# A change to a kernel

A Trainium2 kernel in raw Bass for eight cores. Each change is traced through the code before it is run; then its result is given, and at the end why.

## The inputs

From the reference program:

~~~python
D_MODEL = 1024
BATCH = 8
SEQ = 2048
DEPTH = 1
DEC_BATCH = 128
DEC_SEQ = 8
PAST_LEN = 16384
MIX_WIDTH = D_MODEL
A_WIDTH = MIX_WIDTH // 2
B_WIDTH = MIX_WIDTH - A_WIDTH
H_A = 4
DK_A = A_WIDTH // H_A
DV_A = A_WIDTH // H_A
H_B = 4
DK_B = B_WIDTH // H_B
DV_B = B_WIDTH // H_B
IN_WIDTH = 4 * A_WIDTH + 4 * B_WIDTH
D_FF = 2816
CONV_W = 3
CHUNK = 64
ROPE_BASE = 10000.0
EPS = 1e-6
F32 = jnp.float32
def setup_inputs(seed: int = 0) -> dict:
    key = jax.random.key(seed)
    ks = jax.random.split(key, 20)
    nrm = jax.random.normal
    return {
        "x_prompt": nrm(ks[0], (BATCH, SEQ, D_MODEL), F32),
        "x_sample": nrm(ks[1], (DEC_BATCH, DEC_SEQ, D_MODEL), F32),
        "state_hgrn": 0.3 * nrm(ks[2], (DEPTH, DEC_BATCH, H_A, DK_A, DV_A), F32),
        "state_ret": 0.3 * nrm(ks[3], (DEPTH, DEC_BATCH, H_B, DK_B, DV_B), F32),
        "state_conv": nrm(ks[4], (DEPTH, DEC_BATCH, CONV_W - 1, 2 * D_FF), F32),
        "w_norm1": 1.0 + 0.02 * nrm(ks[5], (DEPTH, D_MODEL), F32),
        "w_in": nrm(ks[6], (DEPTH, D_MODEL, IN_WIDTH), F32) * D_MODEL ** -0.5,
        "hgrn_lb": 0.1 * nrm(ks[7], (DEPTH + 1, A_WIDTH), F32),
        "hgrn_norm_w": 1.0 + 0.02 * nrm(ks[8], (DEPTH, DV_A), F32),
        "ret_norm_w": 1.0 + 0.02 * nrm(ks[9], (DEPTH, DV_B), F32),
        "w_out": nrm(ks[10], (DEPTH, MIX_WIDTH, D_MODEL), F32) * MIX_WIDTH ** -0.5,
        "w_norm2": 1.0 + 0.02 * nrm(ks[11], (DEPTH, D_MODEL), F32),
        "w_ffn_in": nrm(ks[12], (DEPTH, D_MODEL, 2 * D_FF), F32) * D_MODEL ** -0.5,
        "conv_w": nrm(ks[13], (DEPTH, CONV_W, 2 * D_FF), F32) * CONV_W ** -0.5,
        "conv_b": 0.02 * nrm(ks[14], (DEPTH, 2 * D_FF), F32),
        "w_ffn_out": nrm(ks[15], (DEPTH, D_FF, D_MODEL), F32) * D_FF ** -0.5,
        "w_norm_f": 1.0 + 0.02 * nrm(ks[16], (D_MODEL,), F32),
    }
~~~

## The kernel

This version passes the check below. Parts that the changes do not touch are left out, as marked.

~~~python
import contextlib
import numpy as np
import ml_dtypes
import concourse.bass as bass
import concourse.mybir as mybir
from concourse.bass_utils import run_bass_kernel_spmd
F32 = mybir.dt.float32
BF16 = mybir.dt.bfloat16
AF = mybir.ActivationFunctionType
ALU = mybir.AluOpType
AX = mybir.AxisListType
EPS = 1e-6
NT = 17
# ... lines 14 to 28 left out
class Own:
    def __init__(self, sem):
        self.sem, self.n = sem, 0
    def mark(self, ins):
        ins.then_inc(self.sem, 1)
        self.n += 1
        return self.n
def build_program():
# ... lines 37 to 41 left out
    x_d = din("x", [NT * 128, 1024])
# ... lines 43 to 52 left out
    wnf_d = din("wnf", [128, 1024])
    rope_d = din("rope", [NT, 128, 192])
    cbf_d = din("cbf", [128, 388], BF16)
    idf_d = din("idf", [128, 128])
    y_d = dout("y", [NT * 128, 1024])
# ... lines 58 to 62 left out
    x1_d = nc.dram_tensor("x1s", [NT, 128, 1024], F32).ap()
# ... lines 64 to 66 left out
    X = [mem.alloc("X", [128, 1024], F32) for _ in range(4)]
# ... lines 68 to 72 left out
    st = mem.alloc("st", [128, 16], F32)
# ... lines 74 to 81 left out
    S = nc.alloc_sbuf_tensor_at("S", [128, 8, 128], F32, offset=s_off)
    wnf = nc.alloc_sbuf_tensor_at("wnf", [128, 1024], F32, offset=s_off)
# ... lines 84 to 109 left out
    actT = mem.alloc("actT", [128, 22, 512], BF16)
# ... lines 111 to 141 left out
    Wfo = mem.alloc("Wfo", [128, 22, 1024], BF16)
    mem.off = max(r2_end, mem.off)
    xj = mem.alloc("xj", [128, 1024], BF16)
# ... lines 145 to 170 left out
    PS = nc.alloc_psum_tensor("ps", [128, 4096], F32)
    PSb16 = PS[:].bitcast(BF16)
    def bank(i):
        return PS[:, i * 512:(i + 1) * 512]
# ... lines 175 to 242 left out
    def dbank(ti, hf):
        return S0 + (2 * ti + hf) % 3
    XS2 = (2, 3, 0)
    with contextlib.ExitStack() as stack:
        def sem(name):
            return stack.enter_context(nc.semaphore(name))
# ... lines 249 to 252 left out
        l_wout, l_wnf = sem("l_wout"), sem("l_wnf")
        l_wfi = [sem("l_wfi%d" % i) for i in range(10)]
        l_wfo = [sem("l_wfo%d" % i) for i in range(6)]
        l_sin, o_sin = [sem("l_sin%d" % i) for i in range(2)], [sem("o_sin%d" % i) for i in range(2)]
        l_sc, o_sc = [sem("l_sc%d" % i) for i in range(2)], [sem("o_sc%d" % i) for i in range(2)]
        o_x1 = [sem("o_x1_%d" % i) for i in range(4)]
        o_h2, l_h2, o_s, o_nc = sem("o_h2"), sem("l_h2"), sem("o_s"), sem("o_nc")
        l_r = [sem("l_r%d" % i) for i in range(3)]
        o_y = [sem("o_y%d" % i) for i in range(3)]
        own_a, own_d, own_p = sem("own_a"), sem("own_d"), sem("own_p")
        p_init, d_cst, a_cst = sem("p_init"), sem("d_cst"), sem("a_cst")
        a_sq, p_rs, a_xn, t_xn, d_hT = sem("a_sq"), sem("p_rs"), sem("a_xn"), sem("t_xn"), sem("d_hT")
        t_f, t_q, t_rk, t_va, t_vb, t_ga, t_gb = (sem("t_f"), sem("t_q"), sem("t_rk"), sem("t_va"), sem("t_vb"),
                                                  sem("t_ga"), sem("t_gb"))
        a_th, a_ff, a_kk, d_qT, d_kT, d_rope, p_rp = (sem("a_th"), sem("a_ff"), sem("a_kk"), sem("d_qT"), sem("d_kT"),
                                                      sem("d_rope"), sem("p_rp"))
        t_kT, t_qk, a_ktok, a_qk = sem("t_kT"), sem("t_qk"), sem("a_ktok"), sem("a_qk")
        a_va, a_vb, a_ga, a_gb = sem("a_va"), sem("a_vb"), sem("a_ga"), sem("a_gb")
        t_rq, t_q32, d_q32 = sem("t_rq"), sem("t_q32"), sem("d_q32")
        t_sc, d_scm = sem("t_sc"), sem("d_scm")
        t_o, t_u, d_S, p_S, p_Sb = sem("t_o"), sem("t_u"), sem("d_S"), sem("p_S"), sem("p_Sb")
        d_sm = sem("d_sm")
        a_osq, d_mv, p_mv, p_nm, a_on, d_og = (sem("a_osq"), sem("d_mv"), sem("p_mv"), sem("p_nm"), sem("a_on"),
                                               sem("d_og"))
        t_og, a_ogT, t_y, d_x1 = sem("t_og"), sem("a_ogT"), sem("t_y"), sem("d_x1")
        a_sq2, p_rs2, a_xn2, t_xn2, d_h2 = sem("a_sq2"), sem("p_rs2"), sem("a_xn2"), sem("t_xn2"), sem("d_h2")
        p_sinb, d_qz, d_vb, t_so, a_so, t_us, d_us, p_sn, a_sn = (
            sem("p_sinb"), sem("d_qz"), sem("d_vb"), sem("t_so"), sem("a_so"), sem("t_us"), sem("d_us"), sem("p_sn"),
            sem("a_sn"))
        t_up, a_cv, a_cy, d_cv, p_cv, a_sgl, p_act = (sem("t_up"), sem("a_cv"), sem("a_cy"), sem("d_cv"), sem("p_cv"),
                                                      sem("a_sgl"), sem("p_act"))
# ... lines 284 to 289 stand in the diff
            def load_x(i):
                e.dma_start(out=X[i % 4][:], in_=x_d[tile_of(i % 17) * 128:tile_of(i % 17) * 128 + 128, :]
                            ).then_inc(l_x[i % 4], 16)
            def load_rope(i):
                e.dma_start(out=rope[i % 3][:].rearrange("p a c -> p (a c)"), in_=rope_d[tile_of(i)]
                            ).then_inc(l_rope[i % 3], 16)
            def load_sin(u):
                if u >= 2:
                    e.wait_ge(o_sin[u % 2], 16 * (u // 2))
                c = 1024 * (u % 2)
                e.dma_start(out=Sin[u % 2][:].rearrange("p j v -> p (j v)"), in_=ss_d[u // 2, :, c:c + 1024]
                            ).then_inc(l_sin[u % 2], 16)
            def store_sin(u):
                c = 1024 * (u % 2)
                e.wait_ge(p_sn, u + 1)
                e.dma_start(out=nss_d[u // 2, :, c:c + 1024], in_=Sin[u % 2][:].rearrange("p j v -> p (j v)")
                            ).then_inc(o_sin[u % 2], 16)
            n_x1 = [0] * 4
            def store_x1(k):
                e.wait_ge(d_x1, k + 1)
                e.dma_start(out=x1_d[k], in_=X[xslot(k)][:]).then_inc(o_x1[xslot(k)], 16)
                n_x1[xslot(k)] += 1
            def store_h2(k):
                if 4 <= k < 16:
                    e.wait_ge(d_h2, k + 1)
                    e.dma_start(out=h2_d[k], in_=h2st[:].rearrange("p k t -> p (k t)")).then_inc(o_h2, 16)
            load_x(0)
            e.dma_start(out=small[:], in_=small_d).then_inc(l_small, 16)
            e.dma_start(out=cbf[:], in_=cbf_d).then_inc(l_cbf, 16)
            load_x(1)
            load_x(2)
# ... lines 321 to 363 left out
            e.dma_start(out=wnf[:], in_=wnf_d).then_inc(l_wnf, 16)
# ... lines 365 to 371 left out
                e.dma_start(out=ncs_d[:, q * 128:(q + 1) * 128], in_=scR[q % 2][:].rearrange("p f r -> p (f r)")
                            ).then_inc(o_sc[q % 2], 16)
            e.wait_ge(a_xn2, 17)
            e.wait_ge(o_x1[1], 16 * 5)
            e.dma_start(out=cws[:].rearrange("p a f -> p (a f)"), in_=cws_d.rearrange("p a f -> p (a f)")).then_inc(l_cws, 16)
            load_sc(0)
            load_sc(1)
            def load_r(r):
                if r < 3:
                    k = 13 + r
                    e.wait_ge(a_xn2, k + 1)
                    e.wait_ge(o_x1[XS2[r]], 16 * n_x1[XS2[r]])
                else:
                    e.wait_ge(o_y[r % 3], 16 * (r // 3))
                n = DORD[r]
                e.wait_ge(o_x1[xslot(n)], 16 * n_x1[xslot(n)])
                e.dma_start(out=X[XS2[r % 3]][:], in_=x1_d[n]).then_inc(l_r[r % 3], 16)
            for r in range(3):
                load_r(r)
            r = 0
            for s in range(4):
                for q in ((), range(3), range(3, 7), range(7, 11))[s]:
                    store_sc(q)
                    if q + 2 < 11:
                        load_sc(q + 2)
                if s < 3:
                    e.wait_ge(t_up, 44 * (s + 1))
                    e.wait_ge(o_h2, 16 * 12)
                    e.dma_start(out=h2T[:].rearrange("p n k t -> p n (k t)"),
                                in_=h2_d[4 * s + 4:4 * s + 8].rearrange("n p f -> p n f")).then_inc(l_h2, 16)
                if s == 3:
# ... lines 403 to 408 stand in the diff
                        load_r(r + 3)
                    r += 1
            for i in range(2):
# ... lines 412 to 418 stand in the diff
            def load_win(m):
                e.dma_start(out=Win[:, m].rearrange("p k n -> p (k n)"), in_=w_in_d[m], max_dma_last_dim=8192
                            ).then_inc(l_win[m], 16)
            def load_wfi(m):
                e.dma_start(out=Wfi[:, 2 * m:2 * m + 2].rearrange("p c k a f -> p c (k a f)"),
                            in_=w_fi_d[:, 2 * m + 2:2 * m + 4], max_dma_last_dim=8192).then_inc(l_wfi[m + 1], 16)
            def load_wfo(j, ca, cb):
                e.dma_start(out=Wfo[:, ca:cb], in_=w_fo_d[:, ca:cb], max_dma_last_dim=8192).then_inc(l_wfo[j], 16)
            def rs0(i):
                e.wait_ge(a_sq, i + 1)
                k = own.mark(e.tensor_scalar(out=cst[:, 16 + i:17 + i], in0=cst[:, 13 + i:14 + i], scalar1=1.0 / 1024, scalar2=EPS,
                                             op0=ALU.mult, op1=ALU.add))
                e.wait_ge(own_p, k)
                e.tensor_tensor(out=cst[:, 19 + i:20 + i], in0=cst[:, 16 + i:17 + i], in1=mhalf, op=ALU.pow).then_inc(p_rs, 1)
            load_win(FA)
            load_win(QA)
            e.memset(zeros[:], 0.0)
            k = own.mark(e.memset(cst[:, 12:13], -0.5))
            e.wait_ge(own_p, k)
            load_win(RQ)
            load_win(RK)
            rs0(0)
            load_win(VA)
            rs0(1)
            load_win(VB)
            rs0(2)
            load_win(GA)
            load_win(GB)
            e.memset(S[:].rearrange("p h v -> p (h v)"), 0.0)
            for h in range(4):
                e.memset(E[0][:, 4 + h:5 + h], float(GAM[h] ** 128))
# ... lines 450 to 453 left out
            def rsx(i):
                e.wait_ge(a_sq, i + 1)
                k = own.mark(e.tensor_scalar(out=st[:, 1:2], in0=st[:, 0:1], scalar1=1.0 / 1024, scalar2=EPS, op0=ALU.mult,
                                             op1=ALU.add))
                e.wait_ge(own_p, k)
                e.tensor_tensor(out=st[:, 2:3], in0=st[:, 1:2], in1=mhalf, op=ALU.pow).then_inc(p_rs, 1)
            def rs2(k_):
                e.wait_ge(a_sq2, k_ + 1)
                k = own.mark(e.tensor_scalar(out=st[:, 5:6], in0=st[:, 4:5], scalar1=1.0 / 1024, scalar2=EPS, op0=ALU.mult,
                                             op1=ALU.add))
                e.wait_ge(own_p, k)
                e.tensor_tensor(out=st[:, 6:7], in0=st[:, 5:6], in1=mhalf, op=ALU.pow).then_inc(p_rs2, 1)
            def rp(i):
# ... lines 467 to 471 left out
                e.tensor_tensor(out=qtok[:], in0=rt[0][:, 0:4], in1=rt[1][:, 0:4], op=ALU.add)
                e.tensor_tensor(out=ktok[par(i)][:, 4:8], in0=rt[0][:, 4:8], in1=rt[1][:, 4:8], op=ALU.add).then_inc(p_rp, 1)
            def mvp(k):
# ... lines 475 to 478 left out
                j = own.mark(e.tensor_scalar(out=m[:, 4:8], in0=m[:, 0:4], scalar1=-1.0 / 128, scalar2=None, op0=ALU.mult))
                e.wait_ge(own_p, j)
                j = own.mark(e.tensor_tensor(out=m[:, 44:48], in0=m[:, 4:8], in1=m[:, 4:8], op=ALU.mult))
                e.wait_ge(own_p, j)
# ... lines 483 to 486 left out
                j = own.mark(e.tensor_scalar(out=m[:, 24:32], in0=m[:, 8:16], scalar1=1.0 / 128, scalar2=None, op0=ALU.mult))
                e.wait_ge(own_p, j)
                j = own.mark(e.tensor_tensor(out=m[:, 24:32], in0=m[:, 24:32], in1=m[:, 16:24], op=ALU.add))
                e.wait_ge(own_p, j)
                e.tensor_tensor(out=m[:, 32:40], in0=m[:, 24:32], in1=mhalf.broadcast_to([128, 8]), op=ALU.pow).then_inc(p_mv, 1)
                e.wait_ge(p_mv, k + 1)
                e.tensor_tensor(out=m[:, 40:44], in0=m[:, 4:8], in1=m[:, 36:40], op=ALU.mult).then_inc(p_nm, 1)
            def Ssc(k):
                e.wait_ge(d_S, k + 1)
                e.tensor_tensor(out=S[:], in0=S[:], in1=over(E[k % 2][:], 8), op=ALU.mult).then_inc(p_S, 1)
# ... lines 497 to 500 left out
            def esc(u):
                h, j = u // 2, 8 * (u % 2)
                if h < 4:
                    e.wait_ge(d_us, u + 1)
                    e.tensor_tensor(out=Sin[u % 2][:], in0=Sin[u % 2][:], in1=over(ES[:, h, j:j + 8], 8), op=ALU.mult
                                    ).then_inc(p_sn, 1)
                else:
                    e.wait_ge(d_us, u + 1)
                    e.tensor_scalar(out=Sin[u % 2][:], in0=Sin[u % 2][:], scalar1=float(GAM[h - 4] ** 8), scalar2=None, op0=ALU.mult
# ... lines 510 to 549 left out
                        load_wfi(m)
            def tail(c):
                if c == 2:
                    Ssc(15)
                    rs2(14)
                    mvp(15)
                elif c == 3:
                    e.wait_ge(t_o, 16)
                    e.wait_ge(t_u, 16)
                    load_wfo(0, 0, 6)
                    load_wfo(2, 9, 13)
                elif c == 6:
                    mvp(16)
                elif c == 9:
                    e.wait_ge(d_og, 17)
                    e.wait_ge(a_on, 17)
                    load_wfo(1, 6, 9)
                    load_wfo(4, 15, 19)
                elif c == 10:
                    rs2(15)
                elif c == 12:
                    e.wait_ge(t_y, 34)
                    e.dma_start(out=Wfi[:, 16:20].rearrange("p c k a f -> p c (k a f)"), in_=w_fi_d[:, 18:22],
                                max_dma_last_dim=8192).then_inc(l_wfi[9], 16)
                    load_wfo(3, 13, 15)
                elif c == 13:
                    rs2(16)
                elif c == 17:
                    e.wait_ge(t_xn2, 17)
                    e.wait_ge(o_h2, 16 * 12)
# ... lines 580 to 585 stand in the diff
                if r >= 2:
                    e.wait_ge(d_y, r - 1)
                e.tensor_tensor(out=st[:, 10 + r % 2:11 + r % 2], in0=st[:, 9:10], in1=mhalf, op=ALU.pow).then_inc(p_yrs, 1)
            r = 0
            e.wait_ge(l_convw, 16)
            e.wait_ge(t_us, 32)
            def carried(s):
                w0, w1 = convw[:, 0:44], convw[:, 44:88]
                cold = carry[:, s % 2]
                e.wait_ge(a_cy, 44 * s)
                e.tensor_tensor(out=hl[:], in0=cold, in1=w0.rearrange("p (f o) -> p f o", o=1).broadcast_to([128, 44, 2]), op=ALU.mult)
                k = own.mark(e.tensor_tensor(out=hl1[:], in0=cold[:, :, 1], in1=w1, op=ALU.mult))
                e.wait_ge(own_p, k)
                return own.mark(e.tensor_tensor(out=hl[:, :, 0], in0=hl[:, :, 0], in1=hl1[:], op=ALU.add))
            def carried_s(g):
                h_, s_ = hS[g % 2], scR[g % 2][:].rearrange("p f (j r) -> p f j r", r=2)
                def w(a, n):
                    return cws[:, a, 4 * g:4 * g + 4].rearrange("p (f o) -> p f o", o=1).broadcast_to([128, 4, n])
                if g == 0:
                    e.wait_ge(l_cws, 16)
                    e.wait_ge(o_x1[1], 16 * 5)
                if g >= 2:
                    e.wait_ge(p_cvs, 4 * g - 4)
                e.wait_ge(l_sc[g % 2], 16 * (g // 2 + 1))
                e.tensor_tensor(out=h_[:].rearrange("p f j r -> p f (j r)"), in0=scR[g % 2][:], in1=w(0, 32), op=ALU.mult)
                k = own.mark(e.tensor_tensor(out=hS1[:], in0=s_[:, :, :, 1], in1=w(1, 16), op=ALU.mult))
                e.wait_ge(own_p, k)
                e.tensor_tensor(out=h_[:, :, :, 0], in0=h_[:, :, :, 0], in1=hS1[:], op=ALU.add).then_inc(p_hs, 1)
                e.wait_ge(p_hs, g + 1)
            for s in range(4):
                if s == 0:
                    tail(-1)
                else:
                    kc = carried(s)
                    e.wait_ge(own_p, kc)
                for c in range(22):
# ... lines 622 to 624 left out
                    for part in (1, 0):
                        f = 44 * s + 2 * c + (1 - part)
                        gft = part * 22 + c
                        cv = cc[f % 4]
                        if s > 0:
                            e.wait_ge(d_cv, f + 1)
                            e.tensor_tensor(out=cv[:, 0:2], in0=cv[:, 0:2], in1=hl[:, gft, :], op=ALU.add).then_inc(p_cv, 1)
# ... lines 632 to 645 left out
                    if c == 0 and s > 0:
                        e.wait_ge(t_dn, 2 * sum(len(DOWN[x]) for x in range(s)))
                    e.tensor_tensor(out=actT[:, c, :], in0=cc[f % 4][:], in1=sgl[j % 2][:], op=ALU.mult).then_inc(p_act, 1)
                    if q >= 0:
                        cv3 = ccS[q % 2][:].rearrange("p (j t) -> p j t", t=8)
                        e.wait_ge(d_cvs, q + 1)
                        e.tensor_tensor(out=cv3[:, :, 0:2], in0=cv3[:, :, 0:2], in1=hS[(q // 4) % 2][:, q % 4], op=ALU.add
# ... lines 653 to 658 left out
        def tensor(e):
# ... lines 660 to 688 left out
            def rowproj(bk, m, i):
                e.wait_ge(l_win[m], 16)
                for k in range(8):
                    ins = e.matmul(bank(bk), lhsT=hT[i % 3][:, k, :], rhs=Win[:, m, k, :], start=k == 0, stop=k == 7)
# ... lines 693 to 770 left out
            def Psc(i):
# ... lines 772 to 780 left out
                if i >= 2 and i + 1 < NT:
# ... lines 782 to 832 left out
            def Py(k, hf):
                if hf == 0:
# ... lines 835 to 840 left out
                for j in range(8):
                    ins = e.matmul(bank(O0 + hf), lhsT=ogT[:, j, :], rhs=Wout[:, j, hf * 512:(hf + 1) * 512],
# ... lines 843 to 862 left out
            def su(u, i):
# ... lines 864 to 873 left out
                for gi in range(2):
                    p0 = 64 * (u % 2) + 32 * gi
                    e.matmul(bank(S0 + gi), lhsT=ktok[1][p0:p0 + 32, h, :], rhs=vblk[p0:p0 + 32].rearrange("p j v -> p (j v)"),
# ... lines 877 to 915 left out
            for i in range(3, 17):
# ... lines 917 to 932 left out
                if i + 1 < NT:
# ... lines 934 to 963 left out
            def Pdn(s, ti, hf, nd, c):
                n = DOWN[s][ti]
                if nd == 0 and c in WFO:
                    e.wait_ge(l_wfo[WFO.index(c)], 16)
                if n == 16:
                    if hf == 0:
                        e.wait_ge(d_acs, c + 1)
                    lhs = actS[:, c, :]
                else:
                    if ti == 0 and hf == 0:
                        e.wait_ge(p_act, 22 * s + c + 1)
                    lhs = actT[:, c, (n % 4) * 128:(n % 4 + 1) * 128]
                return e.matmul(bank(dbank(ti, hf)), lhsT=lhs, rhs=Wfo[:, c, hf * 512:(hf + 1) * 512], start=c == 0, stop=c == 21)
            for s in range(4):
                if s > 0:
                    e.wait_ge(l_h2, 16 * s)
                for c in range(22):
# ... lines 981 to 985 left out
                    for part in (1, 0):
                        f = 44 * s + 2 * c + (1 - part)
# ... lines 988 to 997 left out
                        for k in range(8):
                            w = W01[:, c, k, part, :] if c < 2 else Wfi[:, c - 2, k, part, :]
                            ins = e.matmul(bank(f % 4), lhsT=w, rhs=h2T[:, :, k, :], start=k == 0, stop=k == 7)
                        ins.then_inc(t_up, 1)
                        if s == 0 and part == 1:
# ... lines 1003 to 1007 left out
                    if q >= 0:
                        cS, pS = q // 2, 1 - q % 2
                        bk = (O1, O0)[q % 2]
# ... lines 1011 to 1015 left out
                        if q % 2 == 1:
                            e.wait_ge(d_dn, 2 * sum(len(DOWN[x]) for x in range(s)))
                        for k in range(8):
                            w = W01[:, cS, k, pS, :] if cS < 2 else Wfi[:, cS - 2, k, pS, :]
                            ins = e.matmul(quarter(bk, 0), lhsT=w, rhs=h2S[:, k, :], start=k == 0, stop=k == 7)
                        ins.then_inc(t_us2, 1)
                    if s == 0:
                        tail(c)
                if s == 0:
                    e.wait_ge(d_x1, 17)
                    e.wait_ge(d_h2, 17)
                    for c0_, c1_ in ((0, 13), (13, 22)):
                        for nd in range(3):
                            for c in range(c0_, c1_):
                                ins = Pdn(s, nd // 2, nd % 2, nd, c)
                            if c1_ == 22:
                                ins.then_inc(t_dn, 1)
                    nd = 3
                else:
                    e.wait_ge(d_dn, nd)
                    for hf in range(2):
                        for c in range(21):
                            Pdn(s, 0, hf, nd + hf, c)
                    for hf in range(2):
                        Pdn(s, 0, hf, nd + hf, 21).then_inc(t_dn, 1)
                    nd += 2
                for ti, n in enumerate(DOWN[s]):
                    for hf in range(2):
                        if 2 * ti + hf < (3 if s == 0 else 2):
                            continue
                        if s > 0 and (ti, hf) == (1, 0):
# ... lines 1047 to 1052 stand in the diff
                        nd += 1
        def scalar(e):
            own = Own(own_a)
            def sqx(i):
                e.wait_ge(l_x[i % 4], 16 * (i // 4 + 1))
                if i >= 3:
                    e.wait_ge(t_xn, i)
                e.activation(out=xn[first(i)][:], in_=X[i % 4][:], func=AF.Square,
                             accum_out=cst[:, 13 + i:14 + i] if i < 3 else st[:, 0:1]).then_inc(a_sq, 1)
            def xnx(i):
                e.wait_ge(p_rs, i + 1)
                e.activation(out=xn[first(i)][:], in_=X[i % 4][:], func=AF.Identity,
                             scale=cst[:, 19 + i:20 + i] if i < 3 else st[:, 2:3]).then_inc(a_xn, 1)
            def thx(i):
                e.wait_ge(t_f, i + 1)
                if i >= 3:
                    e.wait_ge(d_kT, i)
                e.activation(out=th[first(i)][:].rearrange("p h t -> p (h t)"), in_=bank(fbank(i)), func=AF.Tanh, scale=0.5).then_inc(a_th, 1)
            def ffx(i):
                e.wait_ge(a_th, i + 1)
                for h in range(4):
                    e.activation(out=(ff[first(i)][:, h, 0:128] if i > 0 else ff8[:, h, :]), in_=th[first(i)][:, h, :], func=AF.Identity, scale=c1[:, h:h + 1], bias=c0[:, h:h + 1]
                                 ).then_inc(a_ff, 1)
            def kkx(i):
                e.wait_ge(a_ff, 4 * i + 4)
                for h in range(4):
                    ins = e.activation(out=th[first(i)][:, h, :], in_=th[first(i)][:, h, :], func=AF.Identity, scale=nc1[:, h:h + 1],
                                       bias=c1[:, h:h + 1])
                ins.then_inc(a_kk, 1)
            def vax(i):
                e.wait_ge(t_va, i + 1)
                if i >= 2:
                    e.wait_ge(t_u, i - 1)
                e.activation(out=vv[par(i)][:, 0:4, :].rearrange("p h d -> p (h d)"), in_=bank(vabank(i)), func=AF.Copy).then_inc(a_va, 1)
# ... lines 1087 to 1095 left out
            def gax(i):
# ... lines 1097 to 1099 left out
                e.activation(out=sg[gset(i)][:, 0:4, :].rearrange("p h d -> p (h d)"), in_=bank(gabank(i)), func=AF.Silu).then_inc(a_ga, 1)
            def gbx(i):
# ... lines 1102 to 1104 left out
                e.activation(out=sg[gset(i)][:, 4:8, :].rearrange("p h d -> p (h d)"), in_=bank(gbbank(i)), func=AF.Silu).then_inc(a_gb, 1)
# ... lines 1106 to 1122 left out
            def osq(k):
# ... lines 1124 to 1133 left out
                e.activation(out=sq[:], in_=src, func=AF.Square).then_inc(a_osq, 1)
# ... lines 1135 to 1158 left out
            def sq2(k):
# ... lines 1160 to 1162 left out
                e.activation(out=xn2[:], in_=X[xslot(k)][:], func=AF.Square, accum_out=st[:, 4:5]).then_inc(a_sq2, 1)
            def xn2x(k):
                e.wait_ge(p_rs2, k + 1)
                e.activation(out=xn2[:], in_=X[xslot(k)][:], func=AF.Identity, scale=st[:, 6:7]).then_inc(a_xn2, 1)
# ... lines 1167 to 1195 left out
            for i in range(2, 17):
# ... lines 1197 to 1205 left out
                if i + 1 < NT:
# ... lines 1207 to 1259 left out
            for s in range(4):
# ... lines 1261 to 1264 left out
                for c in range(22):
                    for part in (1, 0):
                        f = 44 * s + 2 * c + (1 - part)
                        gft = part * 22 + c
                        cv, up = cc[f % 4], bank(f % 4)
# ... lines 1270 to 1278 left out
                        if s >= 2 and c == 0 and part == 1:
                            e.wait_ge(p_cv, 44 * (s - 1))
                        e.activation(out=carry[:, (s + 1) % 2, gft, :], in_=up[:, 510:512], func=AF.Copy).then_inc(a_cy, 1)
                        if f % 2 == 1:
                            silu(f - 1)
                        elif f == 2:
                            ogTx(14)
                        elif f == 14:
                            ogTx(15)
                    q = sample_ft(s, c)
                    if q >= 0:
                        cS, pS = q // 2, 1 - q % 2
                        gft = pS * 22 + cS
                        up = quarter((O1, O0)[q % 2], 0)
                        e.wait_ge(t_us2, q + 1)
                        if q == 0:
                            e.wait_ge(o_x1[1], 16 * 5)
                        if q >= 2:
                            e.wait_ge(p_cvs, q - 1)
                            if q % 2:
                                e.wait_ge(d_acs, q // 2)
                            else:
                                e.wait_ge(a_sgs, q // 2)
                        e.wait_ge(p_hs, q // 4 + 1)
                        e.activation(out=scR[(q // 4) % 2][:, q % 4, :].rearrange("p (j r) -> p j r", r=2),
                                     in_=up.rearrange("p (j t) -> p j t", t=8)[:, :, 6:8], func=AF.Copy).then_inc(a_nc, 1)
                        e.activation(out=ccS[q % 2][:], in_=up, func=AF.Identity, scale=convw[:, 88 + gft:89 + gft],
                                     bias=convw[:, 132 + gft:133 + gft]).then_inc(a_cvs, 1)
                    j = sample_pair(s, c)
                    if j >= 0:
                        silus(2 * j)
# ... lines 1310 to 1315 stand in the diff
                    e.activation(out=xj[:], in_=X[XS2[r % 3]][:], func=AF.Square, accum_out=st[:, 8:9]).then_inc(a_ysq, 1)
                    r += 1
        def vector(e):
            own = Own(own_d)
            def hTx(i):
                e.wait_ge(t_xn, i + 1)
                if i >= 3:
                    e.wait_ge(t_gb, i - 2)
                e.tensor_tensor(out=hT[i % 3][:], in0=heads(bankb(t1bank(i)), 8), in1=wn1b, op=ALU.mult).then_inc(d_hT, 1)
            marks = {}
            def scan(i):
                p_ = Pc[first(i)]
                if i >= 3:
                    e.wait_ge(d_kT, i)
                    e.wait_ge(d_qT, i)
                    e.wait_ge(own_d, marks["E"])
                if i == 0:
                    e.wait_ge(a_ff, 4)
                    f3, p3 = ff8.rearrange("p h (j t) -> p (h j) t", t=8), p_[:].rearrange("p h (j t) -> p (h j) t", t=8)
                    for a, b, d in ((f3, p3, 1), (p3, f3, 2), (f3, p3, 4)):
                        e.tensor_tensor(out=b[:, :, d:8], in0=a[:, :, d:8], in1=a[:, :, 0:8 - d], op=ALU.mult)
                        k = own.mark(e.tensor_copy(out=b[:, :, 0:d], in_=a[:, :, 0:d]))
                        e.wait_ge(own_d, k)
                    marks["P"] = k
                    marks["E"] = own.mark(e.tensor_copy(out=ES[:], in_=p_[:].rearrange("p h (j t) -> p h j t", t=8)[:, :, :, 7]))
                    return
                for h in range(4):
                    e.wait_ge(a_ff, 4 * i + h + 1)
                    ins = e.tensor_tensor_scan(out=p_[:, h, :], data0=ff[first(i)][:, h, 0:128], data1=zeros[:], initial=1.0,
                                               op0=ALU.mult, op1=ALU.add)
                marks["P"] = own.mark(ins)
# ... lines 1347 to 1349 left out
                marks["E"] = own.mark(e.tensor_copy(out=E[(i - 1) % 2][:, 0:4], in_=p_[:, :, 127]))
            def recip(i):
                e.wait_ge(own_d, marks["P"])
                if i == 0:
                    marks["R"] = own.mark(e.reciprocal(out=ff8, in_=Pc[0][:]))
                    return
                f_ = ff[first(i)]
                k = own.mark(e.reciprocal(out=f_[:, :, 128:129], in_=Pc[first(i)][:, :, 127:128]))
                e.wait_ge(own_d, k)
                for h in range(4):
                    ins = e.tensor_tensor_scan(out=f_[:, h, 127:0:-1], data0=f_[:, h, 127:0:-1], data1=zeros[:, 0:127],
                                               initial=f_[:, h, 128:129], op0=ALU.mult, op1=ALU.add)
                marks["R"] = own.mark(ins)
            def qTx(i):
                src = heads(bank(qbank(i)))
# ... lines 1365 to 1370 left out
                e.tensor_tensor(out=dst, in0=src, in1=Pc[first(i)][:], op=ALU.mult).then_inc(d_qT, 1)
            def kTx(i):
# ... lines 1373 to 1378 left out
                if i == 1:
                    e.tensor_tensor(out=qk32[:, 1, 0:4], in0=th_[:], in1=ff_, op=ALU.mult)
                dst = (kTS[:, 0:4], kT1[:])[i] if i < 2 else qkT[:, 1, 0:4]
                e.tensor_tensor(out=dst, in0=th_[:], in1=ff_, op=ALU.mult).then_inc(d_kT, 1)
            def ropex(i):
# ... lines 1384 to 1387 left out
                def rot(t0, t1, g0, ng):
# ... lines 1389 to 1391 left out
                    e.tensor_tensor(out=t0.rearrange("p g (f d) -> p (g f) d", f=2),
                                    in0=src4[:, g0:g0 + ng].rearrange("p g f d -> p (g f) d"), in1=cs, op=ALU.mult)
                    e.tensor_tensor(out=t1[:, :, 0:64], in0=src4[:, g0:g0 + ng, 1, :], in1=ns, op=ALU.mult)
                    return e.tensor_tensor(out=t1[:, :, 64:128], in0=src4[:, g0:g0 + ng, 0, :], in1=sn, op=ALU.mult)
                if i == 1:
                    for a in range(2):
                        k = own.mark(rot(rtf[0][:], rtf[1][:], 4 * a, 4))
                        e.wait_ge(own_d, k)
                        k = own.mark(e.tensor_tensor(out=qk32tok[:, a], in0=rtf[0][:], in1=rtf[1][:], op=ALU.add))
# ... lines 1401 to 1404 left out
            def q32():
                e.wait_ge(t_q32, 1)
                e.tensor_copy(out=qk32[:, 0, 4:8], in_=heads(bank(S0)))
                e.tensor_copy(out=qk32[:, 1, 4:8], in_=heads(bank(S1))).then_inc(d_q32, 1)
            def mask(i):
# ... lines 1410 to 1412 left out
                e.tensor_tensor(out=scmS[:] if i == 0 else scm[:], in0=heads(PS[:, S0 * 512:(S1 + 1) * 512], 8),
                                in1=rows(maskS if i == 0 else maskP, 8), op=ALU.mult).then_inc(d_scm, 1)
            def Sadd(k):
# ... lines 1416 to 1418 left out
                e.tensor_tensor(out=S[:], in0=heads(PS[:, S0 * 512:(S1 + 1) * 512], 8), in1=S[:], op=ALU.add).then_inc(d_S, 1)
            def stats(k):
                m = mv[k % 2]
                o2 = heads(bank(O1)) if k < 16 else oS[:, 4:8]
# ... lines 1423 to 1425 left out
                e.tensor_reduce(out=m[:, 0:4], in_=o2, axis=AX.X, op=ALU.add).then_inc(d_sm, 1)
                e.tensor_reduce(out=m[:, 8:16], in_=sq[:], axis=AX.X, op=ALU.add).then_inc(d_mv, 1)
            def ogx(k):
                e.wait_ge(a_on, k + 1)
                e.wait_ge(a_gb, pos(k) + 1)
                e.tensor_tensor(out=og[:], in0=og[:], in1=sg[gset(pos(k))][:], op=ALU.mult).then_inc(d_og, 1)
            def x1x(k):
                if k == 16:
                    e.wait_ge(l_x[1], 16 * 5)
                for hf in range(2):
                    Xh = X[xslot(k)][:, hf * 512:(hf + 1) * 512]
                    e.wait_ge(t_y, 2 * k + hf + 1)
                    ins = e.tensor_tensor(out=Xh, in0=bank(O0 + hf), in1=Xh, op=ALU.add)
                ins.then_inc(d_x1, 1)
            def h2x(k):
# ... lines 1441 to 1449 left out
                e.tensor_tensor(out=dst, in0=heads(bankb(S1), 8), in1=wn2b, op=ALU.mult).then_inc(d_h2, 1)
# ... lines 1451 to 1461 left out
            def vb(u):
                h = u // 2
                if u % 2 == 0:
                    if u >= 2:
                        e.wait_ge(t_us, 2 * u)
                    e.tensor_tensor(out=vblk[:], in0=vv[1][:, h:h + 1, :].broadcast_to([128, 4, 128]), in1=over(vmask, 4),
                                    op=ALU.mult).then_inc(d_vb, 1)
            def uadd(u):
                e.wait_ge(p_sinb, u + 1)
                for gi in range(2):
                    Sf = Sin[u % 2][:, 4 * gi:4 * gi + 4].rearrange("p j v -> p (j v)")
                    e.wait_ge(t_us, 2 * u + gi + 1)
                    ins = e.tensor_tensor(out=Sf, in0=bank(S0 + gi), in1=Sf, op=ALU.add)
# ... lines 1475 to 1478 left out
            e.tensor_scalar(out=c0, in0=cst[:, 28:32], scalar1=0.25, scalar2=0.75, op0=ALU.mult, op1=ALU.add).then_inc(d_cst, 1)
            e.tensor_scalar(out=c1, in0=cst[:, 28:32], scalar1=-0.25, scalar2=0.25, op0=ALU.mult, op1=ALU.add).then_inc(d_cst, 1)
            e.tensor_scalar(out=nc1, in0=cst[:, 28:32], scalar1=0.25, scalar2=-0.25, op0=ALU.mult, op1=ALU.add).then_inc(d_cst, 1)
# ... lines 1482 to 1503 left out
            for i in range(2, 17):
# ... lines 1505 to 1523 left out
                if i + 1 < NT:
# ... lines 1525 to 1529 left out
            def tail(c):
                if c == -1:
                    ogx(14)
                elif c == 0:
                    mask(16)
                elif c == 1:
                    x1x(14)
                    Sadd(15)
                elif c == 2:
                    stats(15)
                elif c == 5:
                    ogx(15)
                elif c == 6:
                    stats(16)
                    h2x(14)
                elif c == 8:
                    ogx(16)
                elif c == 9:
                    x1x(15)
                elif c == 12:
                    h2x(15)
                    x1x(16)
                elif c == 16:
                    h2x(16)
            def products(q):
                e.wait_ge(a_sgs, q // 2 + 1)
                e.wait_ge(p_cvs, q + 1)
                e.tensor_tensor(out=actS[:, q // 2, :], in0=ccS[q % 2][:], in1=sglS[:], op=ALU.mult).then_inc(d_acs, 1)
            def yx(r):
                xs = X[XS2[r % 3]]
# ... lines 1560 to 1565 stand in the diff
            for s in range(4):
                if s == 0:
                    tail(-1)
                for c in range(22):
                    for part in (1, 0):
                        f = 44 * s + 2 * c + (1 - part)
                        gft = part * 22 + c
                        w0, w1 = convw[:, gft:gft + 1], convw[:, 44 + gft:45 + gft]
                        cv, up = cc[f % 4], bank(f % 4)
                        e.wait_ge(a_cv, f + 1)
                        e.wait_ge(a_cy, f + 1)
                        k = own.mark(e.scalar_tensor_tensor(out=cv[:, 1:512], in0=up[:, 0:511], scalar=w1, in1=cv[:, 1:512],
                                                            op0=ALU.mult, op1=ALU.add))
                        e.wait_ge(own_d, k)
                        e.scalar_tensor_tensor(out=cv[:, 2:512], in0=up[:, 0:510], scalar=w0, in1=cv[:, 2:512],
                                               op0=ALU.mult, op1=ALU.add).then_inc(d_cv, 1)
                    q = sample_ft(s, c)
                    if q >= 0:
                        cS, pS = q // 2, 1 - q % 2
                        gft = pS * 22 + cS
                        w0, w1 = convw[:, gft:gft + 1], convw[:, 44 + gft:45 + gft]
                        up3 = quarter((O1, O0)[q % 2], 0).rearrange("p (j t) -> p j t", t=8)
                        cv3 = ccS[q % 2][:].rearrange("p (j t) -> p j t", t=8)
                        e.wait_ge(a_cvs, q + 1)
                        k = own.mark(e.scalar_tensor_tensor(out=cv3[:, :, 1:8], in0=up3[:, :, 0:7], scalar=w1, in1=cv3[:, :, 1:8],
                                                            op0=ALU.mult, op1=ALU.add))
                        e.wait_ge(own_d, k)
                        e.scalar_tensor_tensor(out=cv3[:, :, 2:8], in0=up3[:, :, 0:6], scalar=w0, in1=cv3[:, :, 2:8], op0=ALU.mult,
                                               op1=ALU.add).then_inc(d_cvs, 1)
                    j = sample_pair(s, c)
                    if j >= 0:
                        products(2 * j + 1)
                    if s == 0:
                        tail(c)
                    if c == 1 and s > 0:
                        yx(r)
                        r += 1
                for ti, n in enumerate(DOWN[s]):
                    xs = XS2[nd // 2 % 3]
                    e.wait_ge(l_r[nd // 2 % 3], 16 * (nd // 6 + 1))
# ... lines 1606 to 1611 stand in the diff
                        yx(r)
                        r += 1
            yx(r)
        block.sync(sync)
        block.gpsimd(pool)
        block.tensor(tensor)
        block.scalar(scalar)
        block.vector(vector)
    return nc
def _consts():
    bf = ml_dtypes.bfloat16
    s = np.arange(128)
    ident = np.eye(128, dtype=np.float32)
    maskP = (s[:, None] <= s[None, :]).astype(np.float32)
    maskS = ((s[:, None] <= s[None, :]) & ((s[:, None] // 8) == (s[None, :] // 8))).astype(np.float32)
    vmask = ((s[:, None] // 8) % 4 == np.arange(4)[None, :]).astype(np.float32)
    cbf = np.concatenate([ident, maskP, maskS, vmask], axis=1).astype(bf)
    half = 64
    inv = (1.0 / (np.float32(10000.0) ** (np.arange(half, dtype=np.float32) / np.float32(half)))).astype(np.float32)
    rope = np.zeros((NT, 128, 3, 64), dtype=np.float32)
    for gi in range(NT):
        p = (gi * 128 + s) if gi < 16 else (PAST_LEN + (s % 8))
        ang = (p.astype(np.float32)[:, None] * inv[None, :]).astype(np.float32).astype(np.float64)
        rope[gi, :, 0], rope[gi, :, 1], rope[gi, :, 2] = np.cos(ang), np.sin(ang), -np.sin(ang)
    tab = np.zeros((128, 32), dtype=np.float32)
    for a, tau in ((0, s), (1, s % 8)):
        for h in range(4):
            tab[:, 4 * a + h] = GAM[h] ** (-(tau + 1.0)) * (128.0 ** -0.5)
            tab[:, 8 + 8 * a + h] = EPS
            tab[:, 12 + 8 * a + h] = EPS * GAM[h] ** (-2.0 * (tau + 1.0))
    return cbf, rope.reshape(NT, 128, 192), tab, ident
FT_ORDER = [p * 22 + c for c in range(22) for p in (1, 0)]
_CACHE = {}
def kernel(x_prompt, x_sample, state_hgrn, state_ret, state_conv, w_norm1, w_in, hgrn_lb,
# ... lines 1646 to 1663 left out
    wnf = np.ascontiguousarray(np.broadcast_to(np.asarray(w_norm_f, f32)[None, :], (128, 1024)))
# ... lines 1665 to 1669 left out
    shared = {
        "w_in": win, "w_out": wout, "w_fi": wfi, "w_fo": wfo,
        "cws": np.ascontiguousarray(convw[:, 0:88].reshape(128, 2, 44)[:, :, FT_ORDER]), "small": small, "tab": tab, "convw": convw, "wnf": wnf, "rope": rope, "cbf": cbf, "idf": ident,
    }
    in_maps = []
    for c in range(8):
        xs = np.concatenate([np.asarray(x_prompt[c], f32), np.asarray(x_sample[16 * c:16 * c + 16], f32).reshape(128, 1024)], axis=0)
        m = dict(shared)
        m["x"] = np.ascontiguousarray(xs)
# ... lines 1679 to 1697 left out
~~~

## The check

Each version is built for the chip and then run in the instruction-level simulator with its race detector on. The run must end, and the outputs must be finite and agree with the reference within bounds. A version can fail by a data race, a semaphore race, a deadlock, NaN or inf, wrong values, a read of memory that it has not written, or a refusal by the build. The simulator fills memory that was never written with NaN and refuses most reads of bytes that still belong to an earlier tile.

## Change 1, to the kernel above

~~~diff
--- before.py
+++ after.py
@@ -284,6 +284,7 @@
         t_us2, p_hs, a_nc, a_cvs, d_cvs, p_cvs, a_sgs, d_acs = (sem("t_us2"), sem("p_hs"), sem("a_nc"), sem("a_cvs"),
                                                                 sem("d_cvs"), sem("p_cvs"), sem("a_sgs"), sem("d_acs"))
         l_cws = sem("l_cws")
+        d_yl = sem("d_yl")
         t_dn, d_dn, a_ysq, p_yrs, d_y = sem("t_dn"), sem("d_dn"), sem("a_ysq"), sem("p_yrs"), sem("d_y")
         block = stack.enter_context(nc.Block())
         def sync(e):
@@ -403,6 +404,12 @@
                     e.wait_ge(a_cy, 176)
                     e.dma_start(out=ncp_d, in_=carry[:, 0].rearrange("p f r -> p (f r)")).then_inc(o_nc, 16)
                 for n in DOWN[s]:
+                    if r == NT - 1:
+                        for hf, ready in enumerate((d_yl, d_y)):
+                            e.wait_ge(ready, 1 if hf == 0 else NT)
+                            e.dma_start(out=y_d[n * 128:(n + 1) * 128, hf * 512:hf * 512 + 512],
+                                        in_=X[XS2[r % 3]][:, hf * 512:hf * 512 + 512]).then_inc(o_y[r % 3], 16)
+                        break
                     e.wait_ge(d_y, r + 1)
                     e.dma_start(out=y_d[n * 128:(n + 1) * 128, :], in_=X[XS2[r % 3]][:]).then_inc(o_y[r % 3], 16)
                     if r + 3 < NT:
@@ -412,7 +419,7 @@
                 e.wait_ge(o_sin[i], 16 * 8)
                 e.wait_ge(o_sc[i], 16 * (6 - i))
             for i in range(3):
-                e.wait_ge(o_y[i], 16 * ((NT - i + 2) // 3))
+                e.wait_ge(o_y[i], 16 * ((NT - i + 2) // 3 + (i == (NT - 1) % 3)))
             e.wait_ge(o_nc, 16)
         def pool(e):
             own = Own(own_p)
@@ -580,6 +587,13 @@
                     load_wfo(5, 19, 22)
             def yrs(r):
                 e.wait_ge(a_ysq, r + 1)
+                if r == NT - 1:
+                    e.wait_ge(a_ysq, r + 2)
+                    k = own.mark(e.tensor_tensor(out=st[:, 12:13], in0=st[:, 12:13], in1=st[:, 13:14], op=ALU.add))
+                    e.wait_ge(own_p, k)
+                    e.wait_ge(a_ysq, r + 3)
+                    k = own.mark(e.tensor_tensor(out=st[:, 8:9], in0=st[:, 12:13], in1=st[:, 14:15], op=ALU.add))
+                    e.wait_ge(own_p, k)
                 k = own.mark(e.tensor_scalar(out=st[:, 9:10], in0=st[:, 8:9], scalar1=1.0 / 1024, scalar2=EPS, op0=ALU.mult,
                                              op1=ALU.add))
                 e.wait_ge(own_p, k)
@@ -1047,6 +1061,14 @@
                             e.wait_ge(d_cvs, sample_thru(s))
                         else:
                             e.wait_ge(d_dn, nd - 2)
+                        if nd == 2 * NT - 1:
+                            for part in range(2):
+                                bk = dbank(ti, hf + part)
+                                for c in range(22):
+                                    ins = e.matmul(bank(bk)[:, 0:256], lhsT=actT[:, c, (n % 4) * 128:(n % 4 + 1) * 128],
+                                                   rhs=Wfo[:, c, 512 + 256 * part:768 + 256 * part], start=c == 0, stop=c == 21)
+                                ins.then_inc(t_dn, 1)
+                            break
                         for c in range(22):
                             ins = Pdn(s, ti, hf, nd, c)
                         ins.then_inc(t_dn, 1)
@@ -1310,6 +1332,13 @@
                     if s == 0:
                         tail(c)
                 for n in DOWN[s]:
+                    if r == NT - 1:
+                        e.wait_ge(p_yrs, r)
+                        for j, (b0, b1) in enumerate(((0, 512), (512, 768), (768, 1024))):
+                            e.wait_ge(d_dn, 2 * r + 1 + j)
+                            e.activation(out=xj[:, b0:b1], in_=X[XS2[r % 3]][:, b0:b1], func=AF.Square, accum_out=st[:, 12 + j:13 + j]
+                                         ).then_inc(a_ysq, 1)
+                        break
                     e.wait_ge(d_dn, 2 * r + 2)
                     if r >= 1:
                         e.wait_ge(p_yrs, r)
@@ -1560,6 +1589,12 @@
                 if r == 0:
                     e.wait_ge(l_wnf, 16)
                 e.wait_ge(p_yrs, r + 1)
+                if r == NT - 1:
+                    e.scalar_tensor_tensor(out=xs[:, 0:512], in0=xs[:, 0:512], scalar=st[:, 10 + r % 2:11 + r % 2], in1=wnf[:, 0:512],
+                                           op0=ALU.mult, op1=ALU.mult).then_inc(d_yl, 1)
+                    e.scalar_tensor_tensor(out=xs[:, 512:1024], in0=xs[:, 512:1024], scalar=st[:, 10 + r % 2:11 + r % 2],
+                                           in1=wnf[:, 512:1024], op0=ALU.mult, op1=ALU.mult).then_inc(d_y, 1)
+                    return
                 e.scalar_tensor_tensor(out=xs[:], in0=xs[:], scalar=st[:, 10 + r % 2:11 + r % 2], in1=wnf[:], op0=ALU.mult, op1=ALU.mult
                                        ).then_inc(d_y, 1)
             nd = r = 0
@@ -1606,6 +1641,12 @@
                     for hf in range(2):
                         Xh = X[xs][:, hf * 512:(hf + 1) * 512]
                         e.wait_ge(t_dn, nd + 1)
+                        if nd == 2 * NT - 1:
+                            for part in range(2):
+                                Xq = X[xs][:, 512 + 256 * part:768 + 256 * part]
+                                e.wait_ge(t_dn, nd + 1 + part)
+                                e.tensor_tensor(out=Xq, in0=bank(dbank(ti, hf + part))[:, 0:256], in1=Xq, op=ALU.add).then_inc(d_dn, 1)
+                            break
                         e.tensor_tensor(out=Xh, in0=bank(dbank(ti, hf)), in1=Xh, op=ALU.add).then_inc(d_dn, 1)
                         nd += 1
                     if ti > 0:
~~~

### Trace

1. The hunks, in order.
 - Semaphores: new `d_yl`.
 - sync: for `r == 16`, the store of `X[XS2[r % 3]]` is split into two half-width DMAs, gated by `d_yl` and `d_y`. Both increment `o_y[1]`.
 - sync, end: the final `o_y` count grows by one for `i == 1`.
 - pool `yrs`: for r = 16 it sums `st` columns 12, 13 and 14 into column 8, with waits on `a_ysq` and `own_p`.
 - tensor: at `nd == 33`, two 256-column accumulation groups go into `dbank(ti, hf)` and `dbank(ti, hf + 1)`, with two `t_dn` increments.
 - scalar: three Square slices into `st` 12 to 14, gated by `d_dn` 33, 34 and 35.
 - vector `yx`: the last scaling is split in halves, `d_yl` then `d_y`.
 - vector adds: at `nd == 33`, two 256-column adds, each incrementing `d_dn`.

2. Sync stores. The index r%3 equals 1 for r = 1, 4, 7, 10, 13, 16, so six stores become seven with the split. The final wait gives (17 - 1 + 2)//3 = 6, plus 1 because (17 - 1) % 3 = 1, so 7*16 = 112. The counts agree. Two DMAs share `o_y[1]` in flight, and the Trainium skill's DMA page warns that an intermediate value on a shared semaphore proves nothing. The only wait after them is for the full total. The earlier wait is `e.wait_ge(o_y[r % 3], 16 * (r // 3))` for `load_r(16)`, at 80. It is issued before either half store, so it cannot be met by them. Closed.

3. The gates of those stores. `d_yl` is incremented once, by the first half's op, and the wait is for 1. `d_y` reaches 17 with the second half's op: sixteen full `yx` calls plus one, so `NT` is right. Columns 0:512 belong to the first op and 512:1024 to the second. The `break` leaves the loop over `DOWN[s]` on its last tile, and `r` is not used for indexing afterwards. Closed.

4. Pool sum. ACT increments `a_ysq` once per earlier row, so it is 16 before r = 16, then 17, 18 and 19.
 - `yrs(16)` waits for 17, then 18, then reads columns 12 and 13. It marks and waits on `own_p`, waits for 19, and reads columns 12 and 14.
 - The write of column 8 is marked and waited on before `tensor_scalar` reads it.
 - Column 8 was last written by ACT at r = 15, which `a_ysq` covers.
 - Are columns 12 to 14 of `st` free? The printed users take 0 to 2, 4 to 6 and 8 to 11, and `st` is 16 wide, so 14:15 is in bounds. Users in the omitted lines cannot be checked.
 All operands are fp32 in SBUF, which GpSimd can access.

5. Scalar. `e.wait_ge(p_yrs, r)` asks for 16 and frees the earlier statistics. Slice 0:512 waits for `d_dn` 33, that is, the add of nd = 32 (hf 0 of the last tile). Slices 512:768 and 768:1024 wait for 34 and 35, the two part adds. These are columns of the same `X` slot, and each slice has its own `accum_out` column. Closed.

6. Vector adds. At nd = 33 the first wait is t_dn >= 34, and part 0 repeats it. Part 1 waits for 35. The tensor side gives 33 increments through nd = 32, then 34 and 35. `Xq` covers 512:768 and 768:1024, matching the `rhs` slices of `Wfo`. The `break` leaves only the hf loop, so the `yx(r)` for the previous row and the final `yx(r)` still follow. The final `yx` waits for p_yrs 17, which follows a_ysq 19 and hence d_dn 35, so its in-place scaling follows both the adds and the ACT reads. Closed.

7. Tensor operands. `bank(bk)[:, 0:256]` lies within one bank. `start=c == 0` opens each group in its own bank, so neither group clears the other's written-bits. The change indexes `actT` directly, which is right only if the last n is not 16. The definition of `DOWN` is left out, so this stays undecided.

8. Tensor bank reuse. `dbank` is `S0 + (2 * ti + hf) % 3`, so a bank returns after three half-tiles.
 - In the original loop, nd = 30 is (ti - 1, 0), nd = 31 is (ti - 1, 1), nd = 32 is (ti, 0) and nd = 33 is (ti, 1).
 - With an illustrative ti = 4 the indices are 6, 7, 8, 9 and the banks S0, S0+1, S0+2, S0. The relation is the same for any last ti of at least 2.
 - For nd = 33 the wait is `e.wait_ge(d_dn, nd - 2)`, that is 31: the add of nd = 30 has finished, which frees the bank of part 0.
 - Part 1 uses `dbank(ti, hf + part)` with hf + part = 2: index 10, bank S0+1, the bank of nd = 31.
 Does anything make PE wait for the add of nd = 31, that is for d_dn >= 32?

9. Testing that question. The PE waits after nd = 31 are d_dn >= 30 before nd = 32 and d_dn >= 31 before nd = 33. The loop over `part` contains matmuls and one `then_inc` per part, with no wait. `Pdn` is not called there, and its own waits concern `l_wfo`, `p_act` and `d_acs`, not `d_dn`. The exception `(ti, hf) == (1, 0)` does not apply to hf = 1.
 On the other side, `e.tensor_tensor(out=Xh, in0=bank(dbank(ti, hf)), in1=Xh, ...)` for nd = 31 waits only for t_dn >= 32, and PE gives that right after nd = 31's matmuls. Its completion raises d_dn to 32, which PE never awaits before part 1. The PE stream between them (22 matmuls of nd = 32 and 22 of part 0) gives elapsed time but no ordering.

10. What the unordered pair is. VectorE reads all 512 columns of the bank in nd = 31, and TensorE's part 1 overwrites columns 0:256 of that bank on 128 partitions, a write against a read in the same bank and quadrants. The Trainium skill's PSUM page says that two engines on one bank and quadrant are not arbitrated and that bank accesses must be guarded by semaphores. The program supplies no such edge. On a usual schedule the add probably finishes first, so values may be right, but a detector that follows semaphore edges finds the pair without overlap.

11. Remaining: part 0's bank is covered by d_dn 31, and its add reads a different bank from the one part 1 writes. The part 1 add waits for 35, after all of part 1's matmuls. No cyclic wait appears: PE needs 31, DVE needs 34 and 35 from PE, ACT needs DVE, pool needs ACT, and the final `yx` needs pool. No deadlock.

12. Weighing. Counts, the final store and the statistics agree. The fault met is that part 1 takes the bank of nd = 31 while PE has waited only for the add of nd = 30. The edge is missing on every schedule. A last tile of n = 16 would add wrong values, but that rests on an unprinted list and would come later. The forecast is a data race on the PSUM bank.

Verdict before the run: it fails with a data race (chance of passing: 6 in 100).

### Result

The version failed with a data race.

~~~text
PsumBankConflict: PSUM bank conflict (core 0): PE WRITE(ps) and the earlier DVE READ(ps) both use PSUM bank 5, partitions 0-31, and nothing orders them: the earlier instruction is DVE instruction #984 and engine PE is only synchronized with DVE instructions through #983.
Prior Instruction I-14262 : DVE TensorTensor out=[dt.float32@X_3_45_set+512:[[1024, 128], [1, 512]]] in=[dt.float32@ps_set+2560:[[4096, 128], [1, 512]], dt.float32@X_3_45_set+512:[[1024, 128], [1, 512]]] op=AluOpType.add  update:S[d_dn]++1
Current Instruction I-9478 :  PE Matmult out=[dt.float32@ps_set+2560:[[4096, 128], [1, 256]]] in=[dt.bfloat16@Wfo_67_116_set+768:[[22528, 128], [1, 256]], dt.bfloat16@actT_40_87_set+384:[[11264, 128], [1, 128]]] start_tensor_calc=True stop_tensor_calc=False tile_size=(128, 128) tile_position=(0, 0) 
~~~

## Trying a fix

Steps 8 to 10 found this fault. DVE instruction #984 is the add of nd = 31. `ps_set+2560` is bank 5, and `Wfo` +768 marks part 1. PE has waited only for `d_dn` 31, through #983; part 1 needs `d_dn` 32 before its first matmul.

~~~diff
--- before.py
+++ after.py
@@ -1065,4 +1065,5 @@
                             for part in range(2):
                                 bk = dbank(ti, hf + part)
+                                e.wait_ge(d_dn, nd - 2 + part)
                                 for c in range(22):
                                     ins = e.matmul(bank(bk)[:, 0:256], lhsT=actT[:, c, (n % 4) * 128:(n % 4 + 1) * 128],
~~~

Part 0 repeats the wait for `d_dn` 31, and part 1 waits for 32, the count raised by the add of nd = 31. That add needs only `t_dn` 32, which PE gave earlier, so no cycle forms. The counts of `t_dn` and `d_dn` stay unchanged. The `actT` offset 384 means n % 4 = 3, so the last tile is not 16. What remains is a possible use of `st` columns 12 to 14 in lines left out. Chance of passing: 93 in 100.

The patched version passed the check.

The pass confirms that `d_dn` 32 was the missing edge, and no clash over `st` columns 12 to 14 was reported; the patched version was not run on a chip. The patch cures the fault and gives up only the overlap of part 1 with the add of nd = 31. For part 0 the wait is redundant. The forecast's "needs only `t_dn` 32" omits the wait on `l_r`, which stands before the add of nd = 30 and is thus already met.

## Why change 1 failed

The rule that decides the case is on the Trainium skill's PSUM page: accesses of two engines to one bank and quadrant are not arbitrated, and a collision corrupts reads. Before the change each half-tile took one bank, so `e.wait_ge(d_dn, nd - 2)` always covered the reader of the bank about to be reused. A chip is exposed whenever the add of nd = 31 has not finished when part 1 starts to write; how often that happens was not measured.

The trace in hindsight. Steps 8 and 9 decided it, and step 10 gave the kind of failure. Step 4 rested partly on left-out lines for the users of `st`; the patched version's pass showed no clash there. Step 7 left open whether the last n is 16; the printed operand is `actT` at +384, offset 3*128, so n % 4 is 3 and 16 is excluded. The patched version, which differs by one wait, settles the remaining counts in the simulator.

To carry over. When a pass over a rotating set of PSUM banks is split so that it takes one more bank, recount the reuse wait for each piece: the extra piece needs the reader one turn later than the original wait covered.
